# A change to a kernel

A Trainium2 kernel in raw Bass. Each change is traced through the code before it is run; then its result is given, and at the end why.

## The inputs

From the reference program:

~~~python
D_MODEL = 1024
BATCH = 1
SEQ = 128
DEPTH = 2
DEC_BATCH = 1
DEC_SEQ = 128
PAST_LEN = 128
GRID_W = 64
EPS = 1e-6
MIN_GATE = 1e-30
ROPE_BASE = 10000.0
Q_BLOCK = 128
H_DA = 8
DA_QK = 32
DA_V = 64
H_RET = 4
RET_DK = 64
RET_DV = 64
RET_CHUNK = 64
H_HG = 4
HG_DK = 64
HG_DV = 64
HG_CHUNK = 16
D_DA_QK = H_DA * 2 * DA_QK
D_DA_V = H_DA * DA_V
D_RET_QK = H_RET * RET_DK
D_RET_V = H_RET * RET_DV
D_HG_K = H_HG * HG_DK
D_HG_V = H_HG * HG_DV
IN_SPLITS = (D_DA_QK, D_DA_QK, D_DA_V,
             D_RET_QK, D_RET_QK, D_RET_V, D_RET_V,
             D_HG_K, D_HG_K, D_HG_K, D_HG_V, D_HG_V)
D_IN = 2 * D_DA_QK + D_DA_V + 2 * D_RET_QK + 2 * D_RET_V + 3 * D_HG_K + 2 * D_HG_V
D_MIX = D_DA_V + D_RET_V + D_HG_V
N_EXPERTS = 16
N_GROUPS = 4
EXPERTS_PER_GROUP = 4
TOP_K = 2
D_EXPERT = 512
MASKED_SCORE = -2.0
kernel_name = "hybrid_diffusion_prefix_step"
~~~

The reference program's inputs, by name, type and shape:

~~~text
x_prompt: float32 [1, 128, 1024]
x_sample: float32 [1, 128, 1024]
cache_k: float32 [1, 2, 128, 8, 2, 32]
cache_v: float32 [1, 2, 128, 8, 64]
state_ret: float32 [1, 2, 2, 4, 64, 64]
state_hgrn: float32 [1, 2, 2, 4, 64, 64]
c: float32 [1, 1024]
c_ctx: float32 [1024]
w_in: float32 [2, 1024, 3840]
w_out: float32 [2, 1024, 1024]
w_ada: float32 [2, 1024, 6144]
b_ada: float32 [2, 6144]
norm_mix: float32 [2, 1024]
norm_ffn: float32 [2, 1024]
da_qnorm: float32 [2, 32]
da_knorm: float32 [2, 32]
da_lambda: float32 [2, 4, 32]
da_subln: float32 [2, 64]
ret_decay: float32 [2, 2, 4]
ret_norm: float32 [2, 64]
hg_lb: float32 [2, 256]
hg_norm: float32 [2, 64]
w_router: float32 [1024, 16]
router_bias: float32 [16]
w_gate: float32 [2, 16, 1024, 512]
w_up: float32 [2, 16, 1024, 512]
w_down: float32 [2, 16, 512, 1024]
~~~

## The kernel

This version passes the check below. Parts that the changes do not touch are left out, as marked.

~~~python
import itertools
import math
from contextlib import ExitStack
import numpy as np
import concourse.bass as bass
from concourse import mybir
from concourse.alu_op_type import AluOpType as ALU
P = 128
D = 1024
KC = D // P
L = 2
NG = 2
# ... lines 13 to 15 left out
NE, DE = 16, 512
KE = DE // P
SLOTS = 64
# ... lines 19 to 21 left out
RING = 8
KH = KC // 2
BLK = 512
FAR = 1024.0
# ... lines 26 to 32 left out
GRID_W = 64
def host_constants():
# ... lines 35 to 50 left out
    at = [(32 * (2 * a + h), g) for h in range(2) for a in range(2) for g in range(NG)]
    c["pickm"] = np.stack([t == row + g for row, g in at], 1)
    at = [(32 * j, g) for j in range(4) for g in range(NG)]
    c["pickg"] = np.stack([(t == row + g) | (t == row + NG) for row, g in at], 1)
    rows = P // GRID_W
    inv = 10000.0 ** (-np.arange(DQ // 4) / (DQ // 4))
    ang = np.concatenate([np.repeat(np.arange(rows), GRID_W)[:, None] * inv, np.tile(np.arange(GRID_W), rows)[:, None] * inv], -1)
# ... lines 58 to 63 stand in the diff
    li = [0.8 - 0.6 * math.exp(-0.3 * l) for l in range(L)]
    c["lami"] = np.tile(np.array([[a, 1.0 - a] for a in li]).reshape(1, -1), (P, 1))
    return {k: np.ascontiguousarray(v, dtype=np.float32) for k, v in c.items()}
class Ledger:
# ... lines 68 to 70 left out
        self.count, self.found, self.where, self.turn = {}, {}, "start", 0
    def made(self, sem, label=None, n=1):
        key = (sem, self.where)
        self.count[key] = self.count.get(key, 0) + n
        if label is not None:
            self.found[(self.place(), *label)] = (sem, self.where, self.count[key])
        return self.where, self.count[key]
    def place(self):
        return (self.where, self.turn) if self.where[0] == "T" else self.where
    def value(self, sem, where, n, cum, turn):
# ... lines 81 to 85 left out
        if where[0] in "TA":
            v += t(f"L{l}")
        if t("T0"):
            rounds = turn if where[0] == "T" else cum[l + (where[0] == "A")]
            v = rounds * t("T0") + v
        return v
TURNS = NE // 2
SECTIONS = [f"{w}{l}" for l in range(L) for w in "LTA"] + ["end"]
class Counts:
    def __init__(self, led, sem):
        self.led, self.sem, self.l, self.t = led, sem, 0, 0
        self.cum = {0: 0}
        self.last = None
    def value(self, sem, where, n):
        return self.led.value(sem, where, n, self.cum, self.t)
    def find(self, label, l=None):
# ... lines 102 to 107 left out
    def before(self, sem, l=None):
        return self.value(sem, f"L{self.l if l is None else l}", 0)
    def of(self, *label, l=None):
        return self.sem(self.find(label, l)[0])
    def at(self, *label, l=None):
        return self.value(*self.find(label, l))
    def makes(self, *label):
        self.last = (label[0], *self.led.made(label[0], label))
        return self.sem(label[0])
    def last_value(self):
        return self.value(*self.last)
    def claim(self, b):
        where, n = self.led.made(f"bank{b}_claim")
        t = self.led.totals
        for w in SECTIONS:
            t[(f"bank{b}_free", w)] = t.get((f"bank{b}_full", w), 0)
        return self.value(f"bank{b}_free", where, n - 1)
    def fills(self, b, *label):
        self.led.made(f"bank{b}_full", label)
        return self.sem(f"bank{b}_full")
    def freed(self, read, *label):
        sem, where, n = self.find(read)
        sem = sem.replace("_full", "_free")
        if label:
            self.led.found[((where, self.led.turn) if where[0] == "T" else where, *label)] = (sem, where, n)
        self.last = (sem, where, n)
        return self.sem(sem)
    def bank(self, *read):
        return int(self.find(read)[0][4])
    def loads(self, s):
        where, n = self.led.made(f"slot{s}_turn")
# ... lines 139 to 142 left out
def build(nc, io, known, final=False):
# ... lines 144 to 146 left out
    led = Ledger(known)
    led.final = final
    ap = io["ap"]
    v = nc.vector
    with ExitStack() as ctx:
        sems = {}
        def S(name):
            if name not in sems:
                sems[name] = ctx.enter_context(nc.semaphore(name))
            return sems[name]
        def sb(name, *shape):
            return ctx.enter_context(nc.sbuf_tensor(name, [P, *shape], f32))
        ps = ctx.enter_context(nc.psum_tensor("ps", [P, 8, BLK], f32))
        ring = sb("ring", RING, KH, BLK)
        x = sb("x", NG, D)
        proj = sb("proj", NG, N_TOK)
        xs = sb("xs", NG, D)
        hnT = sb("hnT", KC, NG * P)
        modX, modG = sb("modX", BLK), sb("modG", L, BLK)
        modTs = sb("modT", L, 4, KC, NG)
        C = {}
# ... lines 168 to 174 left out
        mods = sb("mods", L * 7 * KC)
# ... lines 176 to 190 left out
        wrt, rbias = C["wrt"].rearrange("p (k e) -> p k e", k=KC), C["rbias"]
        lam, lams = sb("lam", 8), sb("lams", 2)
        decT, decin, decend = sb("decT", HR, P), sb("decin", 2, HR // 2, P), sb("decend", HR, 2)
        stat = sb("stat", NG, 64)
        sq, t1, nsq = sb("sq", D), sb("t1", D), sb("nsq", BLK)
# ... lines 196 to 198 left out
        A = sb("A", NG, HR, P)
        e2 = sb("e2", 2, BLK)
# ... lines 201 to 209 left out
        gt, seatno = sb("gt", NG, NE), sb("seatno", NG, NE)
        need = sb("need", 8)
        roundsf = sb("roundsf", L + 1)
        roundsi = ctx.enter_context(nc.sbuf_tensor("roundsi", [P, L + 1], mybir.dt.int32))
        rt = sb("rt", 14, NG, NE)
# ... lines 215 to 217 left out
        xT = pf[:, 4 * BLK:6 * BLK].rearrange("p (k s) -> p k s", k=KC)
        ys = pf[:, 6 * BLK:8 * BLK].rearrange("p (h n) -> p h n", h=2)
        seat, seatG, seatT = (pf[:, 4 * D + i * NG * P:4 * D + (i + 1) * NG * P].rearrange("p (g s) -> p g s", g=NG) for i in range(3))
        rows = xs[:].rearrange("p g (k q) -> p g k q", k=KC)
        gbuf1 = xy[:].rearrange("p a h t -> p a (h t)")
# ... lines 223 to 228 stand in the diff
        def half_blocks(a, lv, z):
            return a.rearrange("p h (n z b) -> p h n z b", z=2, b=1 << lv)[:, :, :, z]
        def block_products(lv):
# ... lines 232 to 252 left out
        def one(i):
            return slice(i, i + 1)
# ... lines 255 to 258 left out
        def _(sp):
# ... lines 260 to 262 left out
            for s in range(RING):
                sp.sem_inc(c.makes(f"slot{s}_used"), 1)
# ... lines 265 to 314 left out
        def _(pe):
            c = Counts(led, S)
            led.where = "start"
            n_slots, n_tr, owed = [0], [0], []
            def mm(*a, **k):
                ins = nc.tensor.matmul(*a, **k)
                return ins
            def pay(ins):
                if owed:
                    ins.then_inc(S(f"slot{owed.pop(0)}_used"), 1)
                return ins
            def slot():
                s = n_slots[0] % RING
                n_slots[0] += 1
                pe.wait_ge(S(f"slot{s}_loaded"), c.loads(s))
                return s
            def sweep(out, lhs, rhs, n, free_group=False):
                for k in range(n):
                    last = mm(out, lhs(k), rhs(k), start=(k == 0), stop=(k == n - 1), skip_group_check=free_group)
                    if k < n - 1:
                        pay(last)
                return last
            def step_pattern(i, d):
                return C["tri"][:, (2 * i + d) * P:(2 * i + d + 1) * P]
            def bank_of_transposes(label, sources, b=None):
                if b is None:
                    b = (0, 3)[n_tr[0] % 2]
                    n_tr[0] += 1
                pe.wait_ge(S(f"bank{b}_free"), c.claim(b))
                for i, src in enumerate(sources):
                    last = nc.tensor.transpose(ps[:, b, i * P:(i + 1) * P], src, C["ident"][:])
                    if i < len(sources) - 1:
                        pay(last)
                last.then_inc(c.fills(b, *label), 1)
            def by_feature(stage, rows):
                transposed(stage, rows)
                copied(stage)
            def transposed(stage, rows):
                for g in range(NG):
                    pe.wait_ge(c.of(rows, g), c.at(rows, g))
# ... lines 355 to 364 stand in the diff
            ada_done = [0, 0]
            def ada_step(l, what, k):
                b = 1
                if k == 0:
                    pe.wait_ge(S(f"bank{b}_free"), c.claim(b))
# ... lines 370 to 376 left out
                if k == KC - 1:
                    last.then_inc(c.fills(b, "ada", l, what), 1)
# ... lines 379 to 383 left out
            for l in range(L):
                c.l = l
                led.where = f"L{l}"
                def modulation_by_feature(l, norm, b=0):
                    pe.wait_ge(c.of("modX", l, norm), c.at("modX", l, norm))
                    pe.wait_ge(S(f"bank{b}_free"), c.claim(b))
                    mv = modX[:].rearrange("p (q k) -> p k q", k=KC)
                    for k in range(KC):
                        for h in range(2):
                            last = mm(ps[64 * h:64 * h + 64, b, 4 * k:4 * k + 4], mv[:, k, :], C["pickm"][:, 4 * h:4 * h + 4], start=True, stop=True)
                            if k < KC - 1:
                                pay(last)
                    last.then_inc(c.fills(b, "modT", l, norm), 1)
                if l == 0:
# ... lines 398 to 414 stand in the diff
                    pe.wait_ge(S(f"bank{b}_free"), c.claim(b))
                    return b
                def by_head(name, p, ss):
                    b = next_bank()
                    for hl in range(2):
                        h = 2 * p + hl
                        for k in range(KC):
                            for d in range(2):
                                col = 64 * h + (256 * d if name == "f" else 0)
                                last = mm(ps[64 * d:64 * d + 64, b, 256 * hl:256 * (hl + 1)], ring[:, ss[k // KH], k % KH, col:col + 64], hnT[:, k, :], start=(k == 0), stop=(k == KC - 1), skip_group_check=True)
                                if not (hl and k == KC - 1 and d):
                                    pay(last)
# ... lines 427 to 432 stand in the diff
                        for k in range(KC):
                            col = 256 * a + P * hp
                            last = mm(ps[:, b, 256 * hp:256 * (hp + 1)], ring[:, ss[k // KH], k % KH, col:col + P], hnT[:, k, :], start=(k == 0), stop=(k == KC - 1))
                            if not (hp and k == KC - 1):
                                pay(last)
                    last.then_inc(c.fills(b, "projP", "r", a), 1)
                    if a:
                        owed.extend(ss)
                def by_token(name, g, half, ss, b=None):
# ... lines 442 to 446 left out
                    if half:
                        last.then_inc(c.fills(b, "projP", name, g), 1)
# ... lines 449 to 451 left out
                def diagonal(g):
# ... lines 453 to 455 left out
                    pe.wait_ge(S(f"bank{b}_free"), c.claim(b))
                    for h in range(HR):
                        last = mm(ps[:, b, h * P:(h + 1) * P], X[:, h, tok(g)], Y[:, h, tok(g)], start=True, stop=True)
                    last.then_inc(c.fills(b, "hD", g), 1)
                def level(g, lv):
                    b = 4 + 2 * g
                    for r in range(2):
                        pe.wait_ge(S(f"bank{b + r}_free"), c.claim(b + r))
# ... lines 464 to 522 left out
                def da_values(g, p):
# ... lines 524 to 534 left out
                    last.then_inc(c.fills(b, "dao", g, p), 1)
                def ret_scores(g):
                    for hl in range(2):
                        pe.wait_ge(S(f"bank{4 + 2 * g + hl}_free"), c.claim(4 + 2 * g + hl))
                    pe.wait_ge(c.of("projS", "r", 0), c.at("projS", "r", 0))
                    pe.wait_ge(c.of("projS", "r", 1), c.at("projS", "r", 1))
                    for hp in range(2):
                        for hl in range(2):
                            q = slice(64 * hl, 64 * hl + 64)
                            last = mm(ps[:, 4 + 2 * g + hl, hp * P:(hp + 1) * P], rkT[q, hp, tok(g)], rqT[q, hp, tok(g)], start=True, stop=True)
                            if hp:
                                last.then_inc(c.fills(4 + 2 * g + hl, "rS", g, hl), 1)
                def ret_values(g):
# ... lines 548 to 558 left out
                    last.then_inc(c.fills(b, "ro", g), 1)
                blocks = {}
                def open_block(name):
                    blocks[name] = [slot(), slot()]
                    return blocks[name]
# ... lines 564 to 570 stand in the diff
                by_head("q", 0, ss)
                by_head("q", 1, ss)
                ada_behind("q")
# ... lines 574 to 597 left out
                b = by_token("i", 1, 0, ss)
                level(0, 6)
                level(1, 6)
# ... lines 601 to 607 stand in the diff
                hg_values(0)
                by_token("v", 0, 1, ss, b)
                da_scores(0, 0)
# ... lines 611 to 647 left out
                for n in range(4):
                    ss = [slot(), slot()]
                    for g in range(NG):
                        b = 4 + 2 * (n % 2) + g
                        pe.wait_ge(S(f"bank{b}_free"), c.claim(b))
# ... lines 653 to 679 stand in the diff
                pe.wait_ge(S("rounds"), l + 2)
                c.cum[l + 1] = count_of_rounds(pe, l + 1)
# ... lines 682 to 688 stand in the diff
                            pe.wait_ge(S(f"bank{half}_free"), c.claim(half))
# ... lines 690 to 696 stand in the diff
                                pair = [slot(), slot()]
                                pe.wait_ge(c.of("xTs", half), c.at("xTs", half))
                                for k in range(KH):
                                    for e, s in enumerate(pair):
                                        last = mm(ps[64 * e:64 * e + 64, 2 + i, :], xT[:, KH * half + k, 64 * e:64 * e + 64], ring[:, s, k, :], start=(half == 0 and k == 0), stop=(half == 1 and k == KH - 1), skip_group_check=True)
                                        if k == KH - 1 and not (half and e):
                                            last.then_inc(S(f"slot{s}_used"), 1)
                                        elif not (half and e and k == KH - 1):
# ... lines 705 to 710 stand in the diff
                        bank_of_transposes(("actT",), [act.rearrange("p (q k) -> p k q", k=KE)[:, k, :] for k in range(KE)], 0)
                        pe.wait_ge(c.of("actTs"), c.at("actTs"))
                        for h in range(2):
                            pe.wait_ge(S(f"bank{2 + h}_free"), c.claim(2 + h))
                        for half in range(2):
                            pair = [slot(), slot()]
                            rows_of = [ring[:, s].rearrange("p k n -> p (k n)").rearrange("p (k n) -> p k n", k=KE // 2) for s in pair]
                            for h in range(2):
                                for k in range(KE // 2):
                                    for e, s in enumerate(pair):
                                        kk = KE // 2 * half + k
                                        last = mm(ps[64 * e:64 * e + 64, 2 + h, :], actT[:, kk, 64 * e:64 * e + 64], rows_of[e][:, k, h * BLK:(h + 1) * BLK], start=(kk == 0), stop=(kk == KE - 1), skip_group_check=True)
                                        if h and k == KE // 2 - 1 and not (half and e):
                                            last.then_inc(S(f"slot{s}_used"), 1)
                                        elif not (half and e and k == KE // 2 - 1):
                                            pay(last)
                                if half:
# ... lines 728 to 738 stand in the diff
                    last.then_inc(c.fills(b, "y", b - 4), 1)
            assert not owed
        @block.vector
        def _(dve):
            c = Counts(led, S)
            led.where = "start"
            tt, ts, stt = v.tensor_tensor, v.tensor_scalar, v.scalar_tensor_tensor
            step = ["dve_step"]
            def st(ins, *label):
                ins.then_inc(c.makes(*(label or (step[0],))), 1)
                dve.wait_ge(S(c.last[0]), c.last_value())
            def red(out, in_, op=ALU.add):
                return v.tensor_reduce(out=out, in_=in_, axis=AX, op=op)
# ... lines 752 to 755 left out
            st(v.tensor_copy(roundsi[:], roundsf[:]), "rounds")
# ... lines 757 to 765 left out
            for l in range(L):
                c.l = l
                led.where = f"L{l}"
                modT = modTs[:, l]
# ... lines 770 to 776 stand in the diff
                    both = modTs[:, l, 2 * norm:2 * norm + 2]
                    tt(both.rearrange("p a k g -> p k a g"), ps[:, b, 0:2 * KC * NG].rearrange("p (k a g) -> p k a g", a=2, g=NG),
                       badaTs[:, l, 2 * norm:2 * norm + 2].rearrange("p a (k o) -> p k a o", o=1).broadcast_to([P, KC, 2, NG]), ALU.add).then_inc(c.freed(("modT", l, norm)), 1)
                    dve.wait_ge(S(c.last[0]), c.last_value())
                    st(stt(out=modTs[:, l, 2 * norm + 1], in0=modTs[:, l, 2 * norm + 1], scalar=1.0, in1=nrmTs[:, l, norm].rearrange("p (k o) -> p k o", o=1).broadcast_to([P, KC, NG]), op0=ALU.add, op1=ALU.mult), "modS", l, norm)
                normed("xn1")
                def shifted(stage, a):
                    if c.l or a:
                        dve.wait_ge(c.of("modS", l, a, l=l - (a == 0)), c.at("modS", l, a, l=l - (a == 0)))
                    for h in range(2):
                        dve.wait_ge(c.of(stage + "T", 0, h), c.at(stage + "T", 0, h))
# ... lines 788 to 791 left out
                        ins.then_inc(c.freed((stage + "T", 0, h), stage + "S", 0, h), 1)
                        dve.wait_ge(S(c.last[0]), c.last_value())
                if l == 0:
                    for h in range(2):
                        dve.wait_ge(c.of("hn1T", 0, h), c.at("hn1T", 0, h))
                        b = c.bank("hn1T", 0, h)
                        v.tensor_copy(hnT[:, KH * h:KH * (h + 1), 0:P], ps[:, b].rearrange("p (k t) -> p k t", k=KH)).then_inc(c.freed(("hn1T", 0, h)), 1)
                        dve.wait_ge(S(c.last[0]), c.last_value())
                    dve.wait_ge(c.of("mod_dma"), c.at("mod_dma"))
# ... lines 801 to 805 left out
                    for k in range(KC):
                        ins = ts(hnT[:, k, 0:P], hnT[:, k, 0:P], modT[:, 1, k, 0:1], modT[:, 0, k, 0:1], ALU.mult, ALU.add)
                        if k % KH == KH - 1:
                            ins.then_inc(c.makes("hn1S0", k // KH), 1)
# ... lines 810 to 816 left out
                    st(tt(lbt[:, 1], bound, lbin[:, 0], ALU.subtract))
                    st(ts(oml[:].rearrange("p l h -> p (l h)"), lbt[:].rearrange("p l h -> p (l h)"), -1.0, 1.0, ALU.mult, ALU.add))
                else:
# ... lines 820 to 826 stand in the diff
                    st(red(lam[:, 0:2], t1[:, 0:64].rearrange("p (a b) -> p a b", a=2)), "lamsum", 0)
                    dve.wait_ge(c.of("lamexp"), c.at("lamexp"))
                    st(tt(lam[:, 4:5], lam[:, 2:3], lam[:, 3:4], ALU.subtract))
# ... lines 830 to 846 left out
                def gates(p):
                    E, R = e2[:, p], F[:, 2 * p:2 * p + 2, :].rearrange("p h t -> p (h t)")
                    dve.wait_ge(c.of("projP", "f", p), c.at("projP", "f", p))
                    b = c.bank("projP", "f", p)
                    ts(E, ps[:, b], -80.0, None, ALU.max).then_inc(c.freed(("projP", "f", p), "zc", p), 1)
                    dve.wait_ge(S(c.last[0]), c.last_value())
# ... lines 853 to 884 left out
                    v.tensor_copy(proj[:, 0, T_OF[name]:T_OF[name] + BLK], ps[:, b]).then_inc(c.freed(("projP", name, 0), "projS", name, 0), 1)
# ... lines 886 to 892 left out
                def level(g, lv):
# ... lines 894 to 900 left out
                    for r in range(2):
                        bank = 4 + 2 * g + r
# ... lines 903 to 1040 left out
                tt(kd[:, 0].rearrange("p h (r d) -> p h r d", r=2), ps[:, c.bank("rkd"), 0:256].rearrange("p (h o d) -> p h o d", h=HR, o=1).broadcast_to([P, HR, 2, DR]), decend[:].rearrange("p h (r o) -> p h r o", o=1).broadcast_to([P, HR, 2, DR]), ALU.mult).then_inc(c.freed(("rkd",), "rkdS"), 1)
                dve.wait_ge(S(c.last[0]), c.last_value())
# ... lines 1043 to 1049 left out
                for g in range(1):
                    for h in range(2):
                        dve.wait_ge(c.of("mixT", g, h), c.at("mixT", g, h))
                        b = c.bank("mixT", g, h)
                        v.tensor_copy(hnT[:, 4 * h:4 * h + 4, g * P:(g + 1) * P], ps[:, b].rearrange("p (k t) -> p k t", k=4)).then_inc(c.freed(("mixT", g, h), "mixS", g, h), 1)
                        dve.wait_ge(S(c.last[0]), c.last_value())
                for n in range(4):
                    for g in range(NG):
                        sl = slice(n * 256, (n + 1) * 256)
                        dve.wait_ge(c.of("gate1"), c.at("gate1"))
                        dve.wait_ge(c.of("out", n, g), c.at("out", n, g))
                        tt(t1[:, 0:256], ps[:, 4 + 2 * (n % 2) + g, 0:256], gbuf1[:, g, sl], ALU.mult).then_inc(c.freed(("out", n, g)), 1)
# ... lines 1062 to 1075 stand in the diff
                hi = rt[:, 3, :, 0:8].rearrange("p g (q a) -> p g q a", a=2)
                lo = rt[:, 4, :, 0:8].rearrange("p g (q a) -> p g q a", a=2)
                st(tt(hi, s4[:, :, :, :, 0], s4[:, :, :, :, 1], ALU.max))
# ... lines 1079 to 1099 left out
                first_best(rt[:, 9], "rank16", NE, rt[:, 12], rt[:, 11])
                st(tt(rt[:, 13], rt[:, 10], rt[:, 12], ALU.add), "picks", 0)
                st(tt(rt[:, 10], rt[:, 13], sc, ALU.mult))
# ... lines 1103 to 1129 stand in the diff
                    led.where = f"T{l}"
# ... lines 1131 to 1142 stand in the diff
                        tt(gs, ps[:, 2], ge, ALU.mult).then_inc(c.freed(("gu", 0)), 1)
                        dve.wait_ge(S(c.last[0]), c.last_value())
                        dve.wait_ge(c.of("gu", 1), c.at("gu", 1))
                        tt(act, ps[:, 3], gs, ALU.mult).then_inc(c.freed(("gu", 1), "act"), 1)
                        dve.wait_ge(S(c.last[0]), c.last_value())
                        dve.wait_ge(c.of("seatT"), c.at("seatT"))
                        v.tensor_copy(seatT, ps[:, 1, 0:NG * P].rearrange("p (g s) -> p g s", g=NG)).then_inc(c.freed(("seatT",), "seatTs"), 1)
                        dve.wait_ge(S(c.last[0]), c.last_value())
# ... lines 1151 to 1159 stand in the diff
                    for h in range(2):
                        sl = slice(h * BLK, (h + 1) * BLK)
                        dve.wait_ge(c.of("gate2"), c.at("gate2"))
                        dve.wait_ge(c.of("y", 2 * g + h), c.at("y", 2 * g + h))
                        tt(t1[:, 0:BLK], ps[:, 4 + 2 * g + h], gbuf2[:, g, sl], ALU.mult).then_inc(c.freed(("y", 2 * g + h)), 1)
                        dve.wait_ge(S(c.last[0]), c.last_value())
# ... lines 1166 to 1168 left out
        def _(acte):
            c = Counts(led, S)
            led.where = "start"
            def st(ins, *label):
                ins.then_inc(c.makes(*(label or (step[0],))), 1)
                acte.wait_ge(S(c.last[0]), c.last_value())
            act_ = nc.scalar.activation
            step = ["act_step"]
            def ex_(out, in_, scale=1.0, **k):
                return act_(out, in_, AF.Exp, scale=scale, **k)
# ... lines 1179 to 1182 left out
            def evac(read, out, *label, fn=None):
                acte.wait_ge(c.of(*read), c.at(*read))
                b = c.bank(*read)
                src = ps[:, b]
                (nc.scalar.copy(out, src) if fn is None else fn(src)).then_inc(c.freed(read, *label), 1)
                acte.wait_ge(S(c.last[0]), c.last_value())
# ... lines 1189 to 1196 left out
            for l in range(L):
# ... lines 1198 to 1208 left out
                def store(dst, src):
                    acte.dma_start(dst, src).then_inc(S("stored"), 16)
# ... lines 1211 to 1217 left out
                def shifted(stage, a):
                    acte.wait_ge(c.of("modS", l, a, l=l - (a == 0)), c.at("modS", l, a, l=l - (a == 0)))
                    for h in range(2):
                        acte.wait_ge(c.of(stage + "T", 1, h), c.at(stage + "T", 1, h))
# ... lines 1222 to 1225 left out
                        ins.then_inc(c.freed((stage + "T", 1, h), stage + "S", 1, h), 1)
                        acte.wait_ge(S(c.last[0]), c.last_value())
                if l == 0:
# ... lines 1229 to 1232 left out
                    for k in range(KC):
                        ins = act_(hnT[:, k, P:2 * P], hnT[:, k, P:2 * P], AF.Identity, bias=modT[:, 0, k, 1:2], scale=modT[:, 1, k, 1:2])
                        if k % KH == KH - 1:
                            ins.then_inc(c.makes("hn1S1", k // KH), 1)
# ... lines 1237 to 1240 left out
                else:
                    shifted("hn1", 0)
                def gate_rows():
                    evac(("ada", l, "g"), modG[:, l], "modG")
# ... lines 1245 to 1251 stand in the diff
                    st(ex_(rdec[:], rdec[:]), "rdec", 0)
                    led.found[(led.where, "rdec")] = led.found[(led.where, "rdec", 0)]
                    acte.wait_ge(c.of("rdecn", 0), c.at("rdecn", 0))
# ... lines 1255 to 1352 left out
                end_state(0, "r", "o_ret")
                squares_of(4, 20, "dao", 1, 1)
                for h in range(2):
# ... lines 1356 to 1365 stand in the diff
                    c.t = r
                    led.where = f"T{l}"
                    step[0] = "act_turn"
# ... lines 1369 to 1384 left out
        def _(pool):
            c = Counts(led, S)
            led.where = "start"
# ... lines 1388 to 1395 stand in the diff
            for l in range(L):
                c.l = l
                led.where = f"L{l}"
                if l:
                    for g in range(NG):
                        pool.wait_ge(c.of("mixed", g, l=l - 1), c.at("mixed", g, l=l - 1))
                loads = [(rowp[:], ap["rows"][one(l)].broadcast_to([P, N_ROW])), (ctx_[:], ap["ctx"][l]), (s0h[:], ap["s0h"][l])]
                for i in range(2):
# ... lines 1404 to 1409 stand in the diff
                led.made("params", ("params",), 16 * len(loads))
                if l:
                    pool.wait_ge(S("rounds"), l + 1)
                    c.cum[l] = count_of_rounds(pool, l)
                def put(ins, *label):
                    ins.then_inc(c.makes(*label), 1)
                    pool.wait_ge(S(c.last[0]), c.last_value())
# ... lines 1417 to 1435 left out
                for a in range(2):
                    for h in range(2):
                        row = 32 * (2 * a + h)
                        pool.dma_start(modG[row:row + NG, l], ap["b_ada"][one(l), (2 + 3 * a) * D + h * BLK:(2 + 3 * a) * D + (h + 1) * BLK].broadcast_to([NG, BLK]), accum_op=ALU.add).then_inc(S("bias"), 16)
                led.made("bias", ("bias",), 64)
                pool.wait_ge(c.of("bias"), c.at("bias"))
                for a in range(2):
                    for h in range(2):
                        row = 32 * (2 * a + h)
                        pool.dma_start(gates_out[l, a, :, h * BLK:(h + 1) * BLK], modG[row:row + NG, l]).then_inc(S("gates_out"), 16)
# ... lines 1446 to 1503 left out
~~~

## The check

Each version is built for the chip and then run in the instruction-level simulator with its race detector on. The run must end, and the outputs must be finite and agree with the reference within bounds. A version can fail by a data race, a semaphore race, a deadlock, NaN or inf, wrong values, a read of memory that it has not written, or a refusal by the build. The simulator fills memory that was never written with NaN and refuses most reads of bytes that still belong to an earlier tile. The race detector takes semaphore waits and drains, with what follows from them, as order. Queue order serves between TensorE's matmuls and transposes, except in the row-tile case below; on another engine it does not order a compute instruction's write after an earlier compute instruction's read, whatever the distance. It also counts as data races, when nothing orders them, two engines on one PSUM bank and 32-partition quadrant, reads included; two matmuls from different row tiles of one tiling mode into one bank and quadrant; and two Pool instructions in which different Q7 cores both read or both write the same 16 partitions, the cores being counted from each operand's start partition. A wait on an engine's compute instruction covers its earlier compute instructions. Most reads of SBUF or PSUM bytes last written under another tensor's name are refused, padding included.

## Change 1, to the kernel above

~~~diff
--- before.py
+++ after.py
@@ -58,6 +58,8 @@
     c["cos"] = np.repeat(np.cos(ang), 2, axis=1)
     sn = np.sin(ang)
     c["sin"] = np.stack([-sn, sn], -1).reshape(P, DQ)
+    c["ones"] = np.ones((P, P))
+    c["over"] = np.tile(np.array([[-1.0] + [float(i * SLOTS) for i in range(1, NG * P // SLOTS)]]), (P, 1))
     c["slot"] = np.tile(np.arange(SLOTS)[None], (P, 1))
     c["rank4"] = np.tile(np.arange(4, 0, -1)[None], (P, 1))
     c["rank16"] = np.tile(np.arange(NE, 0, -1)[None], (P, 1))
@@ -223,6 +225,8 @@
         gbuf2 = eP[:].rearrange("p a n -> p (a n)")[:, 0:NG * D].rearrange("p (g n) -> p g n", g=NG)
         swish_of = {"gg": sq[:, 0:BLK].rearrange("p (g n) -> p g n", g=NG), "rg": sq[:, BLK:D].rearrange("p (g n) -> p g n", g=NG)}
         zero = e2[:, 0, 0:BLK // 2]
+        diag = t1[:, BLK:BLK + NG * P].rearrange("p (g t) -> p g t", g=NG)
+        rexpT = e2[0:NE, 1, 0:NG * P]
         zeros = zero.bitcast(mybir.dt.bfloat16)
         def tok(g):
             return slice(g * P, (g + 1) * P)
@@ -355,10 +359,25 @@
                     xv = xs[:, g].rearrange("p (q k) -> p k q", k=KC)
                     for h in range(2):
                         bank_of_transposes((stage + "T", g, h), [xv[:, 4 * h + k, :] for k in range(4)])
+            def normalized(stage, factors):
+                for g in range(NG):
+                    pe.wait_ge(c.of(factors, g), c.at(factors, g))
+                    xv = x[:, g].rearrange("p (q k) -> p k q", k=KC)
+                    for h in range(2):
+                        b = (0, 3)[n_tr[0] % 2]
+                        n_tr[0] += 1
+                        pe.wait_ge(S(f"bank{b}_free"), c.claim(b))
+                        for k in range(KH):
+                            last = mm(ps[:, b, k * P:(k + 1) * P], xv[:, KH * h + k, :], diag[:, g, :], start=True, stop=True)
+                            if k < KH - 1:
+                                pay(last)
+                        last.then_inc(c.fills(b, stage + "T", g, h), 1)
+            def copied_group(stage, g):
+                for h in range(2):
+                    pe.wait_ge(c.of(stage + "S", g, h), c.at(stage + "S", g, h))
             def copied(stage):
                 for g in range(NG):
-                    for h in range(2):
-                        pe.wait_ge(c.of(stage + "S", g, h), c.at(stage + "S", g, h))
+                    copied_group(stage, g)
             for b in range(8):
                 pe.sem_inc(c.makes(f"bank{b}_free"), 1)
             pe.wait_ge(c.of("silT"), c.at("silT"))
@@ -398,17 +417,15 @@
                     for step in EARLY[0:5]:
                         ada_step(*step)
                     pe.wait_ge(c.of("begin_dma"), c.at("begin_dma"))
-                    transposed("hn1", "xn1")
+                    normalized("hn1", "xn1")
                     for step in EARLY[5:]:
                         ada_step(*step)
                     modulation_by_feature(0, 0)
                 else:
-                    transposed("hn1", "xn1")
-                if l:
-                    copied("hn1")
-                else:
-                    for g in range(NG):
-                        pe.wait_ge(c.of(f"hn1S{g}", 1), c.at(f"hn1S{g}", 1))
+                    normalized("hn1", "xn1")
+                def wait_for_input(g, half):
+                    label = ("hn1S", g, half) if l else (f"hn1S{g}", half)
+                    pe.wait_ge(c.of(*label), c.at(*label))
                 turn_of_banks = itertools.cycle((2, 3, 0))
                 def next_bank():
                     b = next(turn_of_banks)
@@ -427,6 +444,20 @@
                     last.then_inc(c.fills(b, "projP", name, p), 1)
                     if p:
                         owed.extend(ss)
+                def by_head_and_group(name, p, ss):
+                    b = next_bank()
+                    for g in range(NG):
+                        for hl in range(2):
+                            h = 2 * p + hl
+                            for k in range(KC):
+                                if not hl and not k % KH:
+                                    wait_for_input(g, k // KH)
+                                for d in range(2):
+                                    col = 64 * h + (256 * d if name == "f" else 0)
+                                    last = mm(ps[64 * d:64 * d + 64, b, 256 * hl + P * g:256 * hl + P * (g + 1)], ring[:, ss[k // KH], k % KH, col:col + 64], hnT[:, k, tok(g)], start=(k == 0), stop=(k == KC - 1), skip_group_check=True)
+                                    if not (g and hl and k == KC - 1 and d):
+                                        pay(last)
+                    last.then_inc(c.fills(b, "projP", name, p), 1)
                 def by_head_pair(a, ss):
                     b = next_bank()
                     for hp in range(2):
@@ -564,7 +595,7 @@
                 def ada_behind(name):
                     ada_steps(ADA_BEHIND[l]["fqabivsr".index(name)])
                 ss = open_block("f")
-                by_head("f", 0, ss)
+                by_head_and_group("f", 0, ss)
                 by_head("f", 1, ss)
                 ada_behind("f")
                 ss = open_block("q")
@@ -601,7 +632,8 @@
                 by_token("i", 1, 1, ss, b)
                 ada_behind("i")
                 da_transposes(0)
-                pe.wait_ge(c.of("later_dma"), c.at("later_dma"))
+                if not l:
+                    pe.wait_ge(c.of("later_dma"), c.at("later_dma"))
                 pe.wait_ge(c.of("params"), c.at("params"))
                 ss = open_block("v")
                 b = by_token("v", 0, 0, ss)
@@ -653,27 +685,38 @@
                         last = sweep(ps[:, b, 0:256], lambda k: hnT[:, k, g * P:(g + 1) * P], lambda k: ring[:, ss[k // KH], k % KH, 0:256], KC)
                         last.then_inc(c.fills(b, "out", n, g), 1)
                     owed.extend(ss)
-                transposed("hn2", "xn2")
+                if l + 1 < L:
+                    modulation_by_feature(l + 1, 0, 2)
+                normalized("hn2", "xn2")
                 pe.wait_ge(c.of("zeroed"), c.at("zeroed"))
                 for b in range(4, 8):
                     pe.wait_ge(S(f"bank{b}_free"), c.claim(b))
                     mm(ps[:, b, :], zeros[:, 0:P], zeros[:, 0:BLK], start=True, stop=False, skip_group_check=True)
-                copied("hn2")
-                pe.wait_ge(S(f"bank{2}_free"), c.claim(2))
                 for g in range(NG):
-                    last = sweep(ps[:, 2, g * NE:(g + 1) * NE], lambda k: hnT[:, k, g * P:(g + 1) * P], lambda k: wrt[:, k, :], KC)
-                last.then_inc(c.fills(2, "router"), 1)
-                if l + 1 < L:
-                    modulation_by_feature(l + 1, 0)
+                    b = 2 - g
+                    pe.wait_ge(S(f"bank{b}_free"), c.claim(b))
+                    copied_group("hn2", g)
+                    last = sweep(ps[0:NE, b, 0:P], lambda k: wrt[:, k, :], lambda k: hnT[:, k, tok(g)], KC)
+                    last.then_inc(c.fills(b, "router", g), 1)
+                pe.wait_ge(S("bank2_free"), c.claim(2))
                 for g in range(NG):
-                    for h in range(2):
-                        bank_of_transposes(("rows", g, h), [hnT[:, 4 * h + k, g * P:(g + 1) * P] for k in range(4)])
+                    pe.wait_ge(c.of("rexp", g), c.at("rexp", g))
+                    last = mm(ps[:, 2, g * NE:(g + 1) * NE], rexpT[:, tok(g)], C["ident"][0:NE, 0:NE], start=True, stop=True)
+                last.then_inc(c.fills(2, "routerT"), 1)
+                def row_bank(g, h):
+                    bank_of_transposes(("rows", g, h), [hnT[:, 4 * h + k, g * P:(g + 1) * P] for k in range(4)])
+                row_bank(0, 0)
+                row_bank(1, 0)
+                row_bank(0, 1)
                 pe.wait_ge(c.of("picks", 0), c.at("picks", 0))
                 pe.wait_ge(S("bank2_free"), c.claim(2))
-                mm(ps[:, 2, 0:NG * NE], step_pattern(1, 1), rt[:, 13].rearrange("p g e -> p (g e)"), start=True, stop=True)
-                for d in range(2):
-                    last = mm(ps[:, 2, NG * NE:2 * NG * NE], step_pattern(d, 0), rt[:, 13].rearrange("p g e -> p (g e)"), start=(d == 0), stop=(d == 1))
+                picked = rt[:, 13]
+                mm(ps[:, 2, 0:NG * NE], step_pattern(1, 1), picked.rearrange("p g e -> p (g e)"), start=True, stop=False, skip_group_check=True)
+                mm(ps[:, 2, NE:2 * NE], C["ones"][:], picked[:, 0], start=False, stop=True, skip_group_check=True)
+                for g in range(NG):
+                    last = mm(ps[:, 2, 2 * NE:3 * NE], C["ones"][:], picked[:, g], start=(g == 0), stop=(g == 1), skip_group_check=True)
                 last.then_inc(c.fills(2, "ahead"), 1)
+                row_bank(1, 1)
                 for g in range(NG):
                     for h in range(2):
                         pe.wait_ge(c.of("rowsS", g, h), c.at("rowsS", g, h))
@@ -682,7 +725,8 @@
                 with pe.Fori(c.cum[l], c.cum[l + 1]) as r:
                     c.t = r
                     led.where = f"T{l}"
-                    for t in range(TURNS):
+                    led.found[((led.where, 0), "seat", 0)] = ("seat", led.where, 0)
+                    def gather(t):
                         led.turn = t
                         pe.wait_ge(c.of("seat", 0), c.at("seat", 0))
                         for half in range(2):
@@ -690,7 +734,20 @@
                             for k in range(KH):
                                 for g in range(NG):
                                     last = mm(ps[:, half, k * P:(k + 1) * P], rows[:, g, KH * half + k, :], seat[:, g, :], start=(g == 0), stop=(g == 1))
+                                    if not (k == KH - 1 and g):
+                                        pay(last)
                             last.then_inc(c.fills(half, "xT", half), 1)
+                    def scatter(t):
+                        led.turn = t
+                        pe.wait_ge(c.of("seatTs"), c.at("seatTs"))
+                        for h in range(2):
+                            pe.wait_ge(c.of("ys", h), c.at("ys", h))
+                            for g in range(NG):
+                                last = pay(mm(ps[:, 4 + 2 * g + h, :], seatT[:, g, :], ys[:, h, :], start=False, stop=False, skip_group_check=True))
+                        return last
+                    gather(0)
+                    for t in range(TURNS):
+                        led.turn = t
                         for i in range(2):
                             pe.wait_ge(S(f"bank{2 + i}_free"), c.claim(2 + i))
                             for half in range(2):
@@ -705,6 +762,9 @@
                                             pay(last)
                             owed.append(pair[1])
                             last.then_inc(c.fills(2 + i, "gu", i), 1)
+                        if t:
+                            scatter(t - 1)
+                            led.turn = t
                         pe.wait_ge(c.of("seatG", 0), c.at("seatG", 0))
                         bank_of_transposes(("seatT",), [seatG[:, g, :] for g in range(NG)], 1)
                         pe.wait_ge(c.of("act"), c.at("act"))
@@ -728,11 +788,9 @@
                                     last.then_inc(c.fills(2 + h, "yP", h), 1)
                             if half:
                                 owed.append(pair[1])
-                        pe.wait_ge(c.of("seatTs"), c.at("seatTs"))
-                        for h in range(2):
-                            pe.wait_ge(c.of("ys", h), c.at("ys", h))
-                            for g in range(NG):
-                                pay(mm(ps[:, 4 + 2 * g + h, :], seatT[:, g, :], ys[:, h, :], start=False, stop=False, skip_group_check=True))
+                        if t + 1 < TURNS:
+                            gather(t + 1)
+                    scatter(TURNS - 1)
                 led.where = f"A{l}"
                 for b in range(4, 8):
                     last = mm(ps[:, b, :], zeros[:, 0:P], zeros[:, 0:BLK], start=False, stop=True, skip_group_check=True)
@@ -770,7 +828,7 @@
                 def normed(stage):
                     for g in range(NG):
                         dve.wait_ge(c.of(stage + "r", g), c.at(stage + "r", g))
-                        st(ts(xs[:, g], x[:, g], stat[:, g, 2:3], None, ALU.mult), stage, g)
+                        st(ts(diag[:, g], C["ident"][:], stat[:, g, 2:3], None, ALU.mult), stage, g)
                 def modulation_by_feature(l, norm):
                     dve.wait_ge(c.of("modT", l, norm), c.at("modT", l, norm))
                     b = c.bank("modT", l, norm)
@@ -820,7 +878,8 @@
                     shifted("hn1", 0)
                 def layer_constants():
                     dve.wait_ge(c.of("params"), c.at("params"))
-                    dve.wait_ge(c.of("later_dma"), c.at("later_dma"))
+                    if not l:
+                        dve.wait_ge(c.of("later_dma"), c.at("later_dma"))
                     st(v.tensor_copy(lams[:], C["lami"][:, l * 2:l * 2 + 2]))
                     st(tt(t1[:, 0:32], lamp[:, 0], lamp[:, 1], ALU.mult))
                     st(tt(t1[:, 32:64], lamp[:, 2], lamp[:, 3], ALU.mult))
@@ -1062,14 +1121,15 @@
                         dve.wait_ge(S(c.last[0]), c.last_value())
                         lab = ("x1", g) if n == 3 else ()
                         st(tt(x[:, g, sl], x[:, g, sl], t1[:, 0:256], ALU.add), *lab)
+                if l + 1 < L:
+                    modulation_by_feature(l + 1, 0)
                 normed("xn2")
                 shifted("hn2", 1)
-                if l + 1 < L:
-                    modulation_by_feature(l + 1, 0)
                 G4 = lambda a: a.rearrange("p g (q e) -> p g q e", e=4)
-                dve.wait_ge(c.of("rexp"), c.at("rexp"))
+                dve.wait_ge(c.of("routerT"), c.at("routerT"))
                 sc, sel = rt[:, 1], rt[:, 2]
-                st(ts(rt[:, 3], rt[:, 0], 1.0, None, ALU.add))
+                ts(rt[:, 3].rearrange("p g e -> p (g e)"), ps[:, 2, 0:NG * NE], 1.0, None, ALU.add).then_inc(c.freed(("routerT",)), 1)
+                dve.wait_ge(S(c.last[0]), c.last_value())
                 st(v.reciprocal(sc, rt[:, 3]))
                 st(tt(sel, sc, rbias[:].rearrange("p (o e) -> p o e", o=1).broadcast_to([P, NG, NE]), ALU.add))
                 s4 = sel.rearrange("p g (q a z) -> p g q a z", a=2, z=2)
@@ -1103,27 +1163,23 @@
                 st(red(stat[:, 0, 0:NG], rt[:, 10]))
                 st(v.reciprocal(stat[:, 0, 2:4], stat[:, 0, 0:NG]))
                 st(tt(gt[:], rt[:, 10], stat[:, 0, 2:4].rearrange("p (g o) -> p g o", o=1).broadcast_to([P, NG, NE]), ALU.mult))
-                for g in range(NG):
-                    for h in range(2):
-                        if (2 * g + h) % 2:
-                            dve.wait_ge(c.of("rows", g, h), c.at("rows", g, h))
-                            b = c.bank("rows", g, h)
-                            v.tensor_copy(xs[:, g, h * BLK:(h + 1) * BLK], ps[:, b]).then_inc(c.freed(("rows", g, h), "rowsS", g, h), 1)
-                            dve.wait_ge(S(c.last[0]), c.last_value())
+                st(ts(rt[:, 9], rt[:, 13], -FAR, FAR, ALU.mult, ALU.add))
                 dve.wait_ge(c.of("ahead"), c.at("ahead"))
-                st(ts(rt[:, 9], rt[:, 13], -FAR, FAR, ALU.mult, ALU.add))
                 st(tt(seatno[:], rt[:, 9], ps[:, 2, 0:NG * NE].rearrange("p (g e) -> p g e", g=NG), ALU.add))
-                total = rt[:, 12]
-                v.tensor_copy(total, ps[:, 2, NG * NE:2 * NG * NE].rearrange("p (g e) -> p g e", g=NG)).then_inc(c.freed(("ahead",)), 1)
+                red(need[:, 0:1], ps[:, 2, 2 * NE:3 * NE], ALU.max).then_inc(c.freed(("ahead",)), 1)
                 dve.wait_ge(S(c.last[0]), c.last_value())
-                st(tt(seatno[:, 1], seatno[:, 1], total[:, 0], ALU.add))
-                st(tt(rt[:, 11, 0], total[:, 0], total[:, 1], ALU.add))
-                st(red(need[:, 0:1], rt[:, 11, 0], ALU.max))
-                for i in range(1, NG * P // SLOTS):
-                    st(ts(need[:, i:i + 1], need[:, 0:1], float(i * SLOTS), None, ALU.is_gt))
-                st(red(need[:, 4:5], need[:, 1:NG * P // SLOTS]))
-                st(stt(out=roundsf[:, one(l + 1)], in0=need[:, 4:5], scalar=1.0, in1=roundsf[:, one(l)], op0=ALU.add, op1=ALU.add))
-                st(v.tensor_copy(roundsi[:, one(l + 1)], roundsf[:, one(l + 1)]), "rounds")
+                n_over = NG * P // SLOTS
+                st(tt(need[:, 1:1 + n_over], C["over"][:], need[:, 0:1].broadcast_to([P, n_over]), ALU.is_lt))
+                st(red(need[:, 6:7], need[:, 1:1 + n_over]))
+                st(tt(roundsi[:, one(l + 1)], need[:, 6:7], roundsf[:, one(l)], ALU.add), "rounds")
+                by_seat = lambda a, g: a[:, g].rearrange("p (e s) -> p e s", e=2)
+                def at(a, g, t):
+                    return a[:, g, t * 2:t * 2 + 2].rearrange("p (e o) -> p e o", o=1).broadcast_to([P, 2, SLOTS])
+                def seats(t):
+                    for g in range(NG):
+                        st(tt(by_seat(seat, g), C["slot"][:].rearrange("p (o s) -> p o s", o=1).broadcast_to([P, 2, SLOTS]), at(seatno, g, t), ALU.is_equal), "seat", g - 1)
+                seats(0)
+                st(tt(roundsf[:, one(l + 1)], need[:, 6:7], roundsf[:, one(l)], ALU.add))
                 c.cum[l + 1] = count_of_rounds(dve, l + 1)
                 with dve.Fori(c.cum[l], c.cum[l + 1]) as r:
                     c.t = r
@@ -1131,12 +1187,19 @@
                     step[0] = "dve_turn"
                     for t in range(TURNS):
                         led.turn = t
-                        at = lambda a, g: a[:, g, t * 2:t * 2 + 2].rearrange("p (e o) -> p e o", o=1).broadcast_to([P, 2, SLOTS])
-                        by_seat = lambda a, g: a[:, g].rearrange("p (e s) -> p e s", e=2)
+                        if t:
+                            led.turn = t - 1
+                            dve.wait_ge(c.of("seatT"), c.at("seatT"))
+                            led.turn = t
                         for g in range(NG):
-                            st(tt(by_seat(seat, g), C["slot"][:].rearrange("p (o s) -> p o s", o=1).broadcast_to([P, 2, SLOTS]), at(seatno, g), ALU.is_equal), "seat", g - 1)
-                        for g in range(NG):
-                            st(tt(by_seat(seatG, g), by_seat(seat, g), at(gt, g), ALU.mult), "seatG", g - 1)
+                            st(tt(by_seat(seatG, g), by_seat(seat, g), at(gt, g, t), ALU.mult), "seatG", g - 1)
+                        dve.wait_ge(c.of("xT", 1), c.at("xT", 1))
+                        if t == TURNS - 1:
+                            ts(seatno[:], seatno[:], -float(SLOTS), None, ALU.add).then_inc(S("later_seats"), 1)
+                            dve.wait_ge(S("later_seats"), r + 1)
+                        led.turn = t + 1
+                        seats((t + 1) % TURNS)
+                        led.turn = t
                         dve.wait_ge(c.of("gexp"), c.at("gexp"))
                         st(ts(ge, ge, 1.0, None, ALU.add))
                         st(v.reciprocal(ge, ge))
@@ -1151,9 +1214,6 @@
                         dve.wait_ge(c.of("yP", 1), c.at("yP", 1))
                         v.tensor_copy(ys[:, 1], ps[:, 3]).then_inc(c.freed(("yP", 1), "ys", 1), 1)
                         dve.wait_ge(S(c.last[0]), c.last_value())
-                    led.where = "rounds"
-                    ts(seatno[:], seatno[:], -float(SLOTS), None, ALU.add).then_inc(S("later_seats"), 1)
-                    dve.wait_ge(S("later_seats"), r + 1)
                 step[0] = "dve_step"
                 led.where = f"A{l}"
                 for g in range(NG):
@@ -1245,7 +1305,8 @@
                     acte.sem_inc(c.makes("gate_rows"), 1)
                 def layer_constants():
                     acte.wait_ge(c.of("params"), c.at("params"))
-                    acte.wait_ge(c.of("later_dma"), c.at("later_dma"))
+                    if not l:
+                        acte.wait_ge(c.of("later_dma"), c.at("later_dma"))
                     acte.wait_ge(c.of("lamsum", 0), c.at("lamsum", 0))
                     st(ex_(lam[:, 2:4], lam[:, 0:2]), "lamexp", 0)
                     led.found[(led.where, "lamexp")] = led.found[(led.where, "lamexp", 0)]
@@ -1356,10 +1417,12 @@
                     evac(("mixT", 1, h), None, "mixS", 1, h, fn=lambda src: nc.scalar.copy(hnT[:, 4 * h:4 * h + 4, P:2 * P], src.rearrange("p (k t) -> p k t", k=4)))
                 squares("xn2")
                 shifted("hn2", 1)
-                evac(("router",), None, "rexp", fn=lambda src: ex_(rt[:, 0].rearrange("p g e -> p (g e)"), src[:, 0:NG * NE], -1.0))
+                for g in range(NG):
+                    evac(("router", g), None, "rexp", g, fn=lambda src: ex_(rexpT[:, tok(g)], src[0:NE, 0:P], -1.0))
                 acte.wait_ge(c.of("stored"), c.at("stored"))
-                for g in range(NG):
-                    evac(("rows", g, 0), xs[:, g, 0:BLK], "rowsS", g, 0)
+                for h in range(2):
+                    for g in range(NG):
+                        evac(("rows", g, h), xs[:, g, h * BLK:(h + 1) * BLK], "rowsS", g, h)
                 acte.wait_ge(S("rounds"), l + 2)
                 c.cum[l + 1] = count_of_rounds(acte, l + 1)
                 with acte.Fori(c.cum[l], c.cum[l + 1]) as r:
@@ -1388,8 +1451,7 @@
             g_ = nc.gpsimd
             for name, lot in (("cond_dma", [(condT[:], ap["cond"])]),
                               ("begin_dma", [(x[:, 0], ap["x_prompt"][0]), (x[:, 1], ap["x_sample"][0]), (C["begin"][:], ap["begin"])]),
-                              ("mod_dma", [(mods[:], ap["mods"])]),
-                              ("later_dma", [(C["later"][:], ap["later"])])):
+                              ("mod_dma", [(mods[:], ap["mods"])])):
                 for dst, src in lot:
                     pool.dma_start(dst, src).then_inc(S(name), 16)
                 led.made(name, (name,), 16 * len(lot))
@@ -1404,6 +1466,9 @@
                     q = slice(64 * i, 64 * i + 64)
                     loads += [(s0r[q, d].rearrange("p (hp hl) e -> p hl hp e", hl=2)[:, i], ap["s0r"][l, q, d]) for d in range(2)]
                 if not l:
+                    pool.wait_ge(c.of("ada", 0, "x"), c.at("ada", 0, "x"))
+                    pool.dma_start(C["later"][:], ap["later"]).then_inc(S("later_dma"), 16)
+                    led.made("later_dma", ("later_dma",), 16)
                     pool.wait_ge(c.of("s0r_zero"), c.at("s0r_zero"))
                 for dst, src in loads:
                     pool.dma_start(dst, src).then_inc(S("params"), 16)
~~~

### Trace

1. The diff in order.
 - Constants `ones` [128,128] and `over` [128,4].
 - Views `diag` = t1 columns 512..767 and `rexpT` = e2[0:16, 1, 0:256].
 - PE `normalized` (x times `diag`, banks 0/3) replaces `transposed` for hn1 and hn2; `copied_group` is split out.
 - hn1 waits move into `by_head_and_group` for the first "f" head pair.
 - `later_dma` waits become layer 0 only; Pool issues that DMA after `("ada",0,"x")`.
 - `modulation_by_feature(l+1,0,2)` moves ahead of hn2, on bank 2.
 - Router is transposed: banks 2 and 1, ACT exp into `rexpT`, then `routerT` in bank 2.
 - "ahead" sums use `ones`; all `rows` copies go to ACT; rounds use `over`.
 - Expert loop: `gather` one turn ahead, `scatter` one turn behind, `seats` one turn ahead on DVE.

2. `normalized`: is the product right? lhsT is `xv[:, KH*h+k, :]` [128 tokens, 128 features] and rhs is ident times `stat[:, g, 2:3]`, so the output is features by tokens, scaled per token: what transposing the scaled x gave. Four column blocks of 128 fill one 2 KiB bank. Each is a single start matmul, so clearing bits over the bank costs no data.

3. `diag` ordering. DVE writes it with `st(..., stage, g)`, and PE waits `c.of(factors, g)`. DVE at layer 0 now reads `C["ident"]`; it waits `xn1r` from ACT, whose source x comes under the same `begin_dma`; the exact ACT wait is left out. Other printed t1 uses near it are 0:256, 0:64 and 0:BLK, all below column 512. A rewrite for hn2 comes long after PE's hn1 products were consumed. PE reads of x precede DVE's next update, which waits for `out` or `y`, later PE work.

4. `by_head_and_group`. Columns are 256*hl + 128*g, the same layout as before with hnT's (g t) order. For fixed (g, hl), k runs 0..7 with two column tiles d; one group closes before the next start in that bank and quadrant. Could input be read early? Waits fire at hl=0, k=0 and k=4 for each g, before the first read of each half, and `by_head("f",1)` follows them all. Labels: layer 0 has `hn1S0`/`hn1S1` with k//KH, layer 1 has `("hn1S", g, half)`; both are made in printed lines.

5. `later_dma`. Does Pool's wait close a cycle? PE's EARLY ada steps need silT and ring slots, and the modulation that follows needs modX. Nothing printed makes ada depend on "later". The three guarded waits stop layer 1 from looking up a label now made in L0. Which pack holds `ones` and `over` is left out; their first uses follow both transfers.

6. modT moved. PE waits `modX`, bank 2, then fills; DVE after its last `out` waits modT, then `normed("xn2")`. Could ACT be blocked? The printed ACT lines from `squares("xn2")` through the rows make no modX, so it was produced earlier. The order agrees on both engines.

7. Router. g=0 uses bank 2, g=1 bank 1: lhsT wrt[:,k,:] (M=16), rhs hnT, output 16 partitions by 128. `copied_group` gives both g waits before any `rows` transpose. ACT writes exp(-logit) to rexpT[:, tok(g)] after the bank's full wait. PE then waits bank 2 free and `rexp` per g; K=16, identity 16x16, output [128,16] at g*16. Every byte read of rexpT was written. It occupies e2 row 1, while `zeros` is in row 0, so the zeroing operand survives. DVE adds 1 from PSUM and frees bank 2; "ahead" claims it next. Does the sequence stall? ACT needs only router, `stored`, then rows.

8. Rows. PE order (0,0),(1,0),(0,1), ahead, (1,1); ACT evacuates (0,0),(1,0),(0,1),(1,1). Banks 0,3,0,3: the third needs only ACT's first evacuation. DVE produces `picks` without waiting on rows. No cycle.

9. "ahead". The first matmul starts columns 0..31; the second, start=False, finds bits set on 16..31 and adds group 0's totals. Then columns 32..47 start afresh: bits clear, earlier data stays, as the Trainium skill's PSUM page says `first_mm` clears bits and not data. The second g accumulates. Group checks are skipped. `need[:,0]` is the maximum count. `over` = -1, 64, 128, 192, n_over = 4, compare into need[:,1:5], sum in need[:,6]: always-true term plus overflows equals the old 1 + count. need has 8 columns.

10. `seat` counts. Pre-loop `seats(0)` increments seat twice in L0. PE's planted entry gives gather(0) in round 0 value 2. Turn 0's `seats(1)` makes T counts 1,2, so gather(1) waits 4; gather(7) waits 2+14 = 16. At t=7 `seats(0)` makes counts 15,16; round 1's gather(0) waits 2+16 = 18, met exactly. seatno is reduced by 64 before those seats, after `later_seats` reaches r+1.

11. Seat overwrite. DVE turn t writes seatG from seat(t) (synchronised by `st`), waits `xT` 1 of t, meaning both gather halves have read seat, then writes seat(t+1). seatG(t) follows the wait on seatT(t-1); across rounds DVE already waited seatT(7) to copy it. Closed.

12. PE pipeline. Turn 0: gather(0), gu, seatT, actT, down, gather(1). Turn 3: gu, scatter(2), seatT, down, gather(4). Turn 7: no gather, then scatter(7). Bank 1 alternates xT, seatT; bank 0 xT, actT, as before. scatter(t-1) precedes seatT(t) and yP(t), so DVE's overwrites of seatT and the `ys` copies come after its reads. xT(t+1) fills after gu(t) has read the old xT. DVE's wait on xT(t) depends on seat(t) from turn t-1 and bank 1 freed by seatTs(t-1), both earlier on DVE.

13. `owed`. After gu 1 there is one entry: paid at t=0 by the first seatT transpose, later by scatter. After down one entry: paid by gather's first product, or by scatter(7). Each paying instruction follows the slot's last reader, and the Trainium skill's TensorE page has matmuls complete in program order. The list is empty at the loop edge.

14. Weighing. No printed line yields a definite fault. Residual risks are left-out uses of t1's upper half and the constants packing. The riskiest new access is DVE's early overwrite of `seat`, closed by `dve.wait_ge(c.of("xT", 1), c.at("xT", 1))`. The forecast is a pass.

Verdict before the run: it passes the check (chance of passing: 77 in 100).

### Result

The version passed the check.

## Why change 1 passed

A near version deadlocked:

~~~text
DeadlockException: Deadlock detected!
simulate(): machine quiescent with 45 timeline(s) still parked — deadlock:
  core 0 I-1815: parked on SemWait { wait: SyncWait { sync_type: semaphore, id: 118, ant_name: Some("bank0_free"), wait_mode: sem_ge_imm, wait_value: Some(20), wait_reg: None }, receive_overhead_ns: 29 }
  core 0 I-200: parked on SemWait { wait: SyncWait { sync_type: semaphore, id: 100, ant_name: Some("slot0_used"), wait_mode: sem_ge_reg, wait_value: None, wait_reg: Some("SP_tmp_197") }, receive_overhead_ns: 0 }
[cut]
~~~

From that version to this one:

~~~diff
--- before.py
+++ after.py
@@ -687,5 +687,5 @@
                     owed.extend(ss)
                 if l + 1 < L:
-                    modulation_by_feature(l + 1, 0)
+                    modulation_by_feature(l + 1, 0, 2)
                 normalized("hn2", "xn2")
                 pe.wait_ge(c.of("zeroed"), c.at("zeroed"))
@@ -702,5 +702,5 @@
                 for g in range(NG):
                     pe.wait_ge(c.of("rexp", g), c.at("rexp", g))
-                    last = nc.tensor.transpose(ps[:, 2, g * NE:(g + 1) * NE], rexpT[:, tok(g)], C["ident"][0:NE, 0:NE])
+                    last = mm(ps[:, 2, g * NE:(g + 1) * NE], rexpT[:, tok(g)], C["ident"][0:NE, 0:NE], start=True, stop=True)
                 last.then_inc(c.fills(2, "routerT"), 1)
                 def row_bank(g, h):
@@ -1122,8 +1122,8 @@
                         lab = ("x1", g) if n == 3 else ()
                         st(tt(x[:, g, sl], x[:, g, sl], t1[:, 0:256], ALU.add), *lab)
+                if l + 1 < L:
+                    modulation_by_feature(l + 1, 0)
                 normed("xn2")
                 shifted("hn2", 1)
-                if l + 1 < L:
-                    modulation_by_feature(l + 1, 0)
                 G4 = lambda a: a.rearrange("p g (q e) -> p g q e", e=4)
                 dve.wait_ge(c.of("routerT"), c.at("routerT"))
~~~

The easiest place to break was the early `modulation_by_feature(l + 1, 0, 2)`. On PE it now precedes `normalized("hn2", "xn2")`, which alternates banks 0 and 3.

The near version filled modT in default bank 0 there, while DVE still ran its half after `shifted("hn2", 1)`. DVE frees that bank only in `modulation_by_feature`. One of hn2T (0,0) and (0,1) must use bank 0, so PE waits for `bank0_free` while DVE, inside `shifted`, waits for that same hn2T. The message shows I-1815 parked on `bank0_free` at 20: likely PE at this claim. The `slot0_used` wait of I-200, on an SP register, is likely the ring behind it.

Of the three differences, two break the cycle; the third, a router `transpose` turned into `mm`, changes neither a bank nor the order of waits. modT goes to bank 2, and DVE runs `modulation_by_feature(l + 1, 0)` before `normed("xn2")`. By the code either alone would do (not run): with bank 2, `shifted` can finish before modT is freed; with the early DVE call, bank 0 is freed before hn2. In the kernel before the change, PE filled modT after `copied("hn2")` and DVE read it after `shifted`.

The deciding rule comes from the code: a claim waits for the previous reader's release, and each engine meets its waits in program order.

On a chip. No chip run of this version is shown, and a pass in the simulator leaves that open.

The trace in hindsight. The forecast was right. Step 6 decided it: it named bank 2 and "The order agrees on both engines", the two of the three differences from the near version that bear on the deadlock. It did not ask what bank 0 or a late DVE reader would do, and step 14 picked `seat` as the riskiest access instead.

The recounted values hold: seat waits 2, 4, 16 and 18; `over` with 4 columns; one owed entry after gu and one after down.

Steps 3 and 5 rest on left-out lines for ACT's begin wait and the constant packing, step 6 for the place where modX is made, and step 8 for starting at bank 0. The run settles the doubts about t1's upper half and the packing for this simulator.

To carry over. When a PSUM fill is moved ahead of other fills on TensorE, check that its reader frees that bank before that engine waits for a later fill that needs the same bank.
